# A change to a kernel

A Trainium2 kernel in Tile for eight cores. Each change is traced through the code before it is run; then its result is given, and at the end why.

## The inputs

From the reference program:

~~~python
D_MODEL = 1024
BATCH = 1
SEQ = 256
DEPTH = 2
GRID_W = 64
CTX_LEN = 256
BLOCK_Q = 128
RET_CHUNK = 128
ROPE_THETA = 10000.0
EPS = 1e-6
RET_HEADS = 8
RET_HEAD_DIM = 64
GQA_HEADS = 8
GQA_KV_HEADS = 2
GQA_HEAD_DIM = 64
GQA_GROUP = GQA_HEADS // GQA_KV_HEADS
MLA_HEADS = 8
MLA_Q_RANK = 384
MLA_KV_RANK = 256
MLA_NOPE = 64
MLA_ROPE = 32
MLA_V = 64
FFN_DIM = 2816
N_EXPERTS = 8
TOP_K = 2
EXPERT_DIM = 3584
RET_W = RET_HEADS * RET_HEAD_DIM
GQA_QW = GQA_HEADS * GQA_HEAD_DIM
GQA_KW = GQA_KV_HEADS * GQA_HEAD_DIM
L0_WIDTHS = (RET_W, RET_W, RET_W, RET_W, GQA_QW, GQA_KW, GQA_KW)
L0_IN = sum(L0_WIDTHS)
L0_SPLITS = tuple(int(v) for v in np.cumsum(L0_WIDTHS)[:-1])
L1_WIDTHS = (MLA_Q_RANK, MLA_KV_RANK, MLA_ROPE)
L1_IN = sum(L1_WIDTHS)
L1_SPLITS = tuple(int(v) for v in np.cumsum(L1_WIDTHS)[:-1])
kernel_name = "hybrid_retention_gqa_mla_moe_dit"
~~~

The reference program's inputs, by name, type and shape, before any split over the cores:

~~~text
x: bfloat16 [1, 256, 1024]
c: bfloat16 [1, 1024]
ctx: bfloat16 [1, 256, 1024]
c_ctx: bfloat16 [1024]
l0_ada_w: bfloat16 [1024, 6144]
l0_ada_b: bfloat16 [6144]
l0_norm1_g: bfloat16 [1024]
l0_norm2_g: bfloat16 [1024]
l0_w_in: bfloat16 [1024, 2816]
l0_ret_log_decay: bfloat16 [2, 8]
l0_q_norm_g: bfloat16 [64]
l0_k_norm_g: bfloat16 [64]
l0_w_out: bfloat16 [1024, 1024]
l0_ffn_w1: bfloat16 [1024, 2816]
l0_ffn_w3: bfloat16 [1024, 2816]
l0_ffn_w2: bfloat16 [2816, 1024]
l1_ada_w: bfloat16 [1024, 6144]
l1_ada_b: bfloat16 [6144]
l1_norm1_g: bfloat16 [1024]
l1_norm2_g: bfloat16 [1024]
l1_w_in: bfloat16 [1024, 672]
l1_q_lora_g: bfloat16 [384]
l1_kv_lora_g: bfloat16 [256]
l1_w_uq: bfloat16 [384, 768]
l1_w_ukv: bfloat16 [256, 1024]
l1_q_nope_g: bfloat16 [64]
l1_q_rope_g: bfloat16 [32]
l1_k_nope_g: bfloat16 [64]
l1_k_rope_g: bfloat16 [32]
l1_w_out: bfloat16 [512, 1024]
l1_router: bfloat16 [1024, 8]
l1_exp_w1: bfloat16 [8, 1024, 3584]
l1_exp_w3: bfloat16 [8, 1024, 3584]
l1_exp_w2: bfloat16 [8, 3584, 1024]
~~~

## The kernel

This version passes the check below. Parts that the changes do not touch are left out, as marked.

~~~python
import numpy as np
import concourse.bass as bass
from concourse import mybir
BF = mybir.dt.bfloat16
F32 = mybir.dt.float32
ACT = mybir.ActivationFunctionType
ALU = mybir.AluOpType
AX = mybir.AxisListType
GROUPS = [list(range(8))]
EPS = 1e-6
NE = 8
AXES = ("core_a", "core_b", "hbm")
DBG = None
def input_shard_spec():
    a = AXES
    return {
        "x": (None, a, None),
        "ctx": (None, a, None),
        "c": (None, a),
        "c_ctx": (a,),
        "l0_ada_w": (a, None),
        "l1_ada_w": (a, None),
# ... lines 23 to 29 left out
def rope_tables(rot_dim):
    n = 256
    row = np.repeat(np.arange(4), 64).astype(np.float32)
    col = np.tile(np.arange(64), 4).astype(np.float32)
    ad = rot_dim // 2
    inv = (10000.0 ** (-np.arange(0, ad, 2, dtype=np.float32) / ad)).astype(np.float32)
    ang = np.concatenate([row[:, None] * inv, col[:, None] * inv], axis=-1)
    return (np.repeat(np.cos(ang), 2, axis=1).astype(np.float32),
            np.repeat(np.sin(ang), 2, axis=1).astype(np.float32))
def kernel(tc, ins, outs):
    nc = tc.nc
    V, S, G, T, SP = nc.vector, nc.scalar, nc.gpsimd, nc.tensor, nc.sync
# ... lines 42 to 47 left out
    ENG = [mybir.EngineType.PE, mybir.EngineType.Activation, mybir.EngineType.DVE]
    pid = SP.partition_id()
    with tc.sbuf_pool(name="sb", bufs=1) as P, \
         tc.sbuf_pool(name="tmp", bufs=2) as TP, \
         tc.psum_pool(name="ps", bufs=1) as PS, \
         tc.manual_schedule(engines={mybir.EngineType.SP}):
        END = {"cc": 0, "xtok": 0, "vst": 0, "lgst": 0, "ada0": 1, "ada1": 1, "wqk": 1, "wtk": 1, "lg": 1, "grow": 1, "tcb": 1, "tsb": 1,
               "tmm": 5, "tkr": 4, "rtr": 6, "wo0": 2, "fw13": 3, "fw2": 3, "wi1": 4, "wuq": 5, "wukv": 5, "wo1": 6,
               "ccf": 0, "cth": 0, "ch": 0, "scf": 0, "sc": 1, "vt": 1, "lgn": 4, "paa": 0, "pab": 1, "pga": 0, "pgb": 1, "sma": 0, "smb": 1,
               "xT": 2, "hf": 0, "h1": 1, "hA": 1, "lgf": 1, "dist": 1, "dA": 1, "dB": 1, "dt1": 1, "dt2": 1, "lg256": 1, "lgn1": 1,
               "tC": 1, "tS": 1, "growf": 5, "rqT": 1, "rkT": 1, "tok": 1, "sg": 1, "q2": 1, "qs": 1, "qr": 1, "qn": 1, "qb": 1,
               "aqk": 1, "aqT": 1, "akT": 1, "sdx": 1, "sdc": 1, "cat": 1, "st6": 1, "mv": 1, "gv": 1, "grs": 1, "on": 1,
               "ganm": 1, "gap": 1, "gas": 1, "gar": 1, "oS": 1, "oR": 2, "x1": 4, "h2": 2, "hf2": 2, "hB": 3, "fa": 3, "fs": 3, "fr": 4,
               "x2": 6, "h3": 4, "hf3": 4, "lss": 4, "junk": 4, "lr": 4, "lat": 4, "kC": 4, "kS": 4, "krn": 4, "latf": 4, "latT": 5, "lA": 5,
               "nq": 5, "qro": 5, "mv1": 5, "nsq": 5, "rsq": 5, "nss": 5, "nr": 5, "gN": 5, "qC": 5, "qS": 5, "qcat": 5, "kn": 5, "qrs": 5,
               "mqT": 5, "mkT": 5, "manm": 5, "map": 5, "mas": 5, "mar": 5, "mo": 5, "moS": 6, "moR": 6, "h4f": 6, "h4": 6}
        CAP = 196 * 1024
        st = [0]
        placed = []
        def sb(shape, dt, name, end=None):
            n = 2 if dt == BF else 4
            for x in shape[1:]:
                n *= x
            n = (n + 31) // 32 * 32
            a, b = st[0], END.get(name, 8) if end is None else end
            off = 0
            for o, m, c, d in sorted(placed):
                if c <= b and a <= d and o < off + n and off < o + m:
                    off = o + m
            assert off + n <= CAP, (name, off, n)
            placed.append((off, n, a, b))
            return P.tile(shape, dt, name=name, tag=name, offset=off)
        bcount = [0]
        brange = [0, 8]
        def bank(dt=F32, at=None, n=1):
            if at is None:
                at = brange[0] + bcount[0] % (brange[1] - brange[0])
                bcount[0] += 1
            return PS.tile([128, n * (512 if dt == F32 else 1024)], dt, name=f"bank{at}", tag=f"bank{at}_{n}", offset=2048 * at)
        def dbg(name, ap):
            if DBG is not None:
                d = nc.dram_tensor("dbg_" + name, list(ap.shape), ap.dtype)
                nc.gpsimd.dma_start(out=d[:], in_=ap)
                DBG.append("dbg_" + name)
        def after(tile_elem, src_elem, eng=None):
            (eng or G).tensor_copy(tile_elem, src_elem)
        cc = sb([128, 2], BF, "cc")
        SP.dma_start(out=cc[:, 0:1], in_=ins["c"][0].unsqueeze(1))
        S.dma_start(out=cc[:, 1:2], in_=ins["c_ctx"][:].unsqueeze(1))
        ada0 = sb([128, 6144], BF, "ada0")
        SP.dma_start(out=ada0[:, 0:2048], in_=ins["l0_ada_w"][:, 0:2048])
        xtok = sb([64, 1024], BF, "xtok")
        SP.dma_start(out=xtok[0:32, :], in_=ins["x"][0])
        SP.dma_start(out=xtok[32:64, :], in_=ins["ctx"][0])
        vst = sb([128, 128], BF, "vst")
        SP.dma_start(out=vst[0:48, :], in_=ins["l0_ada_b"].rearrange("(a p) -> a p", p=128))
        SP.dma_start(out=vst[48:96, :], in_=ins["l1_ada_b"].rearrange("(a p) -> a p", p=128))
        for i, k in enumerate(("l0_norm1_g", "l0_norm2_g", "l1_norm1_g", "l1_norm2_g")):
            SP.dma_start(out=vst[96 + 8 * i:104 + 8 * i, :], in_=ins[k].rearrange("(a p) -> a p", p=128))
        lgst = sb([5, 128], BF, "lgst")
        SP.dma_start(out=lgst[0:3, :], in_=ins["l1_q_lora_g"].rearrange("(a p) -> a p", p=128))
        SP.dma_start(out=lgst[3:5, :], in_=ins["l1_kv_lora_g"].rearrange("(a p) -> a p", p=128))
        wqk = sb([128, 8, 128], BF, "wqk")
        wtk = sb([128, 8, 320], BF, "wtk")
        lg = sb([128, 2], BF, "lg")
        grow = sb([128, 320], BF, "grow")
        tcb = sb([128, 2, 64], F32, "tcb")
        tsb = sb([128, 2, 64], F32, "tsb")
# ... lines 116 to 119 left out
        def head_loads(dep):
# ... lines 121 to 128 left out
            SP.dma_start(out=wtk[:, :, 0:64], in_=win[:, :, bass.ds(pid * 64 + 1024, 64)])
            SP.dma_start(out=wtk[:, :, 64:128], in_=win[:, :, bass.ds(pid * 64 + 1536, 64)])
            SP.dma_start(out=ada0[:, 2048:6144], in_=ins["l0_ada_w"][:, 2048:6144])
            for i in range(2):
                SP.dma_start(out=lg[:, i:i + 1],
                             in_=ins["l0_ret_log_decay"][i:i + 1, bass.ds(pid, 1)].broadcast_to([128, 1]))
            o = 0
            for k, n in (("l0_q_norm_g", 64), ("l0_k_norm_g", 64), ("l1_q_nope_g", 64), ("l1_k_nope_g", 64),
                         ("l1_q_rope_g", 32), ("l1_k_rope_g", 32)):
# ... lines 138 to 144 left out
        G.affine_select(out=idf[:], in_=idf[:], pattern=[[-1, 128]], compare_op=ALU.is_equal, fill=0.0,
                        base=0, channel_multiplier=1)
        ident = sb([128, 128], BF, "ident")
# ... lines 148 to 150 left out
        zero1 = sb([128, 1], F32, "zero1")
        V.memset(zero1[:], 0.0)
        triU = sb([128, 128], BF, "triU")
        G.affine_select(out=triU[:], in_=one1[:], pattern=[[1, 128]], compare_op=ALU.is_gt, fill=0.0, base=0, channel_multiplier=-1)
        triE = sb([8, 3, 8], BF, "triE")
        G.affine_select(out=triE[:, 0:2, :], in_=one1[0:8, 0:16].rearrange("p (a e) -> p a e", a=2), pattern=[[0, 2], [1, 8]],
                        compare_op=ALU.is_gt, fill=0.0, base=0, channel_multiplier=-1)
        G.affine_select(out=triE[:, 2, :], in_=one1[0:8, 0:8], pattern=[[1, 8]],
                        compare_op=ALU.is_equal, fill=0.0, base=0, channel_multiplier=-1)
        iot = sb([128, 512], mybir.dt.float16, "iot")
# ... lines 161 to 163 left out
        I32 = mybir.dt.int32
        def rsqrt(dst, src):
            shp = list(src.shape)
            yi = TP.tile(shp, I32, name="yi", tag="yi")
            V.tensor_scalar(yi[:], src.bitcast(I32), 1, None, op0=ALU.logical_shift_right)
            V.tensor_scalar(yi[:], yi[:], -1.0, float(0x5f375a86), op0=ALU.mult, op1=ALU.add)
            y = yi[:].bitcast(F32)
            t = TP.tile(shp, F32, name="yt", tag="yt")
            for i in range(2):
                V.tensor_tensor(out=t[:], in0=y, in1=y, op=ALU.mult)
                V.scalar_tensor_tensor(t[:], t[:], -0.5, src, op0=ALU.mult, op1=ALU.mult)
                V.scalar_tensor_tensor(dst if i == 1 else y, t[:], 1.5, y, op0=ALU.add, op1=ALU.mult)
# ... lines 176 to 185 left out
        V.tensor_tensor(out=sc[:, 1, :], in0=scf[:], in1=sc[:, 0, :], op=ALU.subtract)
# ... lines 187 to 193 left out
        V.tensor_copy(lgn[:], pl[:, 0:5])
        def ada_part(rhs, psum, w, j0, j1):
            for j in range(j0, j1):
                T.matmul(psum[:, 4 * (j - j0):4 * (j - j0) + 4], lhsT=w[:, j * 128:(j + 1) * 128],
                         rhs=rhs[:].rearrange("p z t -> p (z t)"), start=True, stop=True)
        def allgather(dst, src, pattern):
            with tc.collective(replica_groups=GROUPS, shared_outs=[dst], sems=1) as cc_:
                (recv,) = cc_.sems
                n = cc_.remote_dma_broadcast_einops(dst, src, remote_sem=recv, repeat=pattern)
                cc_.wait_inc(recv, n, acquire=[dst])
        def alltoall(dst, src, pattern):
            with tc.collective(replica_groups=GROUPS, shared_outs=[dst], sems=1) as cc_:
                (recv,) = cc_.sems
                n = cc_.remote_dma_broadcast_einops(dst, src, remote_sem=recv, rearrange=pattern)
                cc_.wait_inc(recv, n, acquire=[dst])
        mod = [sb([128, 48, 2], F32, "mod0"), sb([128, 48, 2], F32, "mod1")]
        def ada_exchange(parts, tag, rhs):
            ncol = sum(2 * (p[3] - p[2]) for p in parts)
            pa = sb([128, ncol], F32, "pa" + tag)
# ... lines 213 to 220 left out
            pg = sb([128, 8, ncol], F32, "pg" + tag)
# ... lines 222 to 233 left out
        gsc = [[sb([128, 8, 2], F32, f"gsc{l}{i}") for i in range(2)] for l in range(2)]
        def mk_gain(l, i):
            j = 8 + 24 * i
            V.scalar_tensor_tensor(gsc[l][i][:], mod[l][:, j:j + 8, :], 1.0,
                                   vt[:, 96 + 16 * l + 8 * i:104 + 16 * l + 8 * i].unsqueeze(2).broadcast_to([128, 8, 2]),
                                   op0=ALU.add, op1=ALU.mult)
# ... lines 240 to 244 left out
        V.tensor_copy(xT[:], px[:, 0:512].rearrange("p (k t) -> p k t", t=64))
        def split(hi, lo, src):
            S.copy(hi, src)
            V.tensor_tensor(out=lo, in0=src, in1=hi, op=ALU.subtract)
        def norm_mod(dst, src, l, i, nt, tg, gain_first=True):
            sq = TP.tile([128, 8, nt], BF, name="sq" + tg, tag="sq")
            S.activation(sq[:], src, ACT.Square)
            pm = bank()
            for k in range(8):
                T.matmul(pm[:, 0:nt], lhsT=onesd[:], rhs=sq[:, k, :], start=(k == 0), stop=(k == 7))
            ms = TP.tile([128, nt], F32, name="ms" + tg, tag="ms")
            V.tensor_scalar(ms[:], pm[:, 0:nt], EPS, None, op0=ALU.add)
            r = TP.tile([128, nt], F32, name="r" + tg, tag="r")
            rsqrt(r[:], ms[:])
            xg = TP.tile([128, 8, nt], F32, name="xg" + tg, tag="t2k")
            s0 = mod[l][:, 24 * i:24 * i + 8, :]
            g0 = gsc[l][i][:]
            if nt == 64:
                v4 = lambda a: a.rearrange("p k (a t) -> p k a t", a=2)
                bc = lambda a: a.unsqueeze(3).broadcast_to([128, 8, 2, 32])
            else:
                v4 = lambda a: a
                bc = lambda a: a[:, :, 0:1].broadcast_to([128, 8, 32])
            rb = r[:].unsqueeze(1).broadcast_to([128, 8, nt])
            if gain_first:
                G.tensor_tensor(out=v4(xg[:]), in0=v4(src), in1=bc(g0), op=ALU.mult)
                V.tensor_tensor(out=xg[:], in0=xg[:], in1=rb, op=ALU.mult)
            else:
                V.tensor_tensor(out=xg[:], in0=src, in1=rb, op=ALU.mult)
                V.tensor_tensor(out=v4(xg[:]), in0=v4(xg[:]), in1=bc(g0), op=ALU.mult)
            V.tensor_tensor(out=v4(dst), in0=v4(xg[:]), in1=bc(s0), op=ALU.add)
        hf = sb([128, 8, 64], F32, "hf")
        h1 = sb([128, 2, 8, 64], BF, "h1")
        norm_mod(hf[:], xT[:], 0, 0, 64, "a", False)
        dbg("h1", hf[:])
        split(h1[:, 0], h1[:, 1], hf[:])
        hA = sb([128, 2, 8, 2, 8, 32], BF, "hA")
        with tc.collective(replica_groups=GROUPS, shared_outs=[hA[:]], sems=4) as cc_:
            for z in range(2):
                for a in range(2):
                    n = cc_.remote_dma_broadcast_einops(hA[:, z, :, a], h1[:, z, :, 32 * a:32 * a + 32], remote_sem=cc_.sems[2 * z + a],
                                                        repeat="R p k t -> S p k R t")
            for z in range(2):
                for a in range(2):
                    cc_.wait_inc(cc_.sems[2 * z + a], n, acquire=[hA[:, z, :, a]])
        ada1 = sb([128, 6144], BF, "ada1")
        SP.dma_start(out=ada1[:], in_=ins["l1_ada_w"][:])
        st[0] = 1
        wo0 = sb([128, 8, 1024], BF, "wo0")
        after(wo0[0:1, 0, 0:1], hA[0:1, 0, 0, 0, 0, 0:1])
        wo_v = ins["l0_w_out"]
        SP.dma_start(out=wo0[0:64, :, :], in_=wo_v[0:512, :].rearrange("(r p) n -> p r n", p=64))
        SP.dma_start(out=wo0[64:128, :, :], in_=wo_v[512:1024, :].rearrange("(r p) n -> p r n", p=64))
        fw13 = sb([128, 2, 8, 352], BF, "fw13")
        fw1, fw3 = fw13[:, 0], fw13[:, 1]
        SP.dma_start(out=fw1, in_=ins["l0_ffn_w1"].rearrange("(k p) n -> p k n", p=128))
        SP.dma_start(out=fw3, in_=ins["l0_ffn_w3"].rearrange("(k p) n -> p k n", p=128))
        fw2 = sb([128, 3, 1024], BF, "fw2")
        SP.dma_start(out=fw2[:, 0:2, :], in_=ins["l0_ffn_w2"][0:256, :].rearrange("(k p) n -> p k n", p=128))
        SP.dma_start(out=fw2[0:96, 2, :], in_=ins["l0_ffn_w2"][256:352, :])
        wi1 = sb([128, 8, 672], BF, "wi1")
        SP.dma_start(out=wi1[:], in_=ins["l1_w_in"].rearrange("(k p) n -> p k n", p=128))
        wuq = sb([128, 3, 96], BF, "wuq")
        SP.dma_start(out=wuq[:], in_=ins["l1_w_uq"].rearrange("(k p) n -> p k n", p=128)[:, :, bass.ds(pid * 96, 96)])
        wukv = sb([128, 2, 128], BF, "wukv")
        SP.dma_start(out=wukv[:], in_=ins["l1_w_ukv"].rearrange("(k p) n -> p k n", p=128)[:, :, bass.ds(pid * 128, 128)])
        SP.dma_start(out=tmm[:], in_=csm[:].rearrange("(t p) n -> p t n", p=128))
        SP.dma_start(out=tkr[0:32, :], in_=csm[bass.ds(pid * 32, 32), :])
        SP.dma_start(out=rtr[:], in_=ins["l1_router"].rearrange("(k p) e -> p k e", p=128))
# ... lines 314 to 341 left out
        V.tensor_tensor(out=dA[:], in0=dA[:], in1=t2[:], op=ALU.add)
# ... lines 343 to 345 left out
        V.tensor_tensor(out=dB[:], in0=t1[:], in1=t2[:], op=ALU.add)
# ... lines 347 to 352 left out
        for z in range(2):
# ... lines 354 to 356 left out
            V.tensor_copy(tC[:, 2:4, z, :], gz)
        def tok_lhs(hall, z, k, i):
            return hall[:, z, k].rearrange("p a r t -> p (a r t)")[:, 128 * i:128 * i + 128]
        pqk = bank()
        ZK = [(z, k) for z in range(2) for k in range(8)]
# ... lines 362 to 383 left out
        V.tensor_tensor(out=q2[:], in0=qk, in1=qk, op=ALU.mult)
# ... lines 385 to 390 left out
        V.tensor_tensor(out=qn[:], in0=qk, in1=qr[:].rearrange("p (i z) -> p i z", z=2).unsqueeze(3).broadcast_to([128, 4, 2, 64]),
                        op=ALU.mult)
        qb = sb([128, 2, 2, 64], F32, "qb")
        V.tensor_tensor(out=qb[:], in0=qn[:, 0:2], in1=tS[:], op=ALU.mult)
        V.tensor_tensor(out=qn[:], in0=qn[:], in1=tC[:], op=ALU.mult)
        aqk = sb([128, 4, 2, 64], F32, "aqk")
        pr_ = lambda a: a.rearrange("p i z (d e) -> p (i z) d e", e=2)
        V.tensor_tensor(out=pr_(aqk[:, 0:2])[:, :, :, 0], in0=pr_(qn[:, 0:2])[:, :, :, 0], in1=pr_(qb[:])[:, :, :, 1], op=ALU.subtract)
        V.tensor_tensor(out=pr_(aqk[:, 0:2])[:, :, :, 1], in0=pr_(qn[:, 0:2])[:, :, :, 1], in1=pr_(qb[:])[:, :, :, 0], op=ALU.add)
# ... lines 400 to 412 left out
        V.tensor_tensor(out=sdx[:].rearrange("p m n -> p (m n)"), in0=pA[:], in1=dA[:].rearrange("p m n -> p (m n)"), op=ALU.mult)
# ... lines 414 to 437 left out
        on = sb([128, 4, 64], F32, "on")
        for i in range(4):
            V.tensor_scalar(on[:, i, :], po[:, 64 * i:64 * i + 64], mv[:, i, 0:1], grs[:, i:i + 1], op0=ALU.subtract, op1=ALU.mult)
        V.tensor_tensor(out=cat[:, :, 0:64], in0=on[:], in1=sg[:], op=ALU.mult)
        def attend(qT, kT, vtile, nq, keys, oname, dt):
# ... lines 443 to 455 left out
            for i in range(nq):
                lo, hi = keys(i)
                n = hi - lo
                pT = bank(dt)
                for m in range(n):
                    T.transpose(pT[:, 128 * m:128 * m + 128], prob[:, i, 128 * m:128 * m + 128], ident[:] if dt == BF else idf[:])
                pTs = TP.tile([128, 512], dt, name=oname + "pt", tag="t2k")
                if i % 2 == 0:
                    V.tensor_copy(pTs[:, 0:128 * n], pT[:, 0:128 * n])
                else:
# ... lines 466 to 471 left out
        V.tensor_tensor(out=cat[:, :, 64:128], in0=pO[:, 0:256].rearrange("p (i d) -> p i d", d=64),
                        in1=rs[:].unsqueeze(2).broadcast_to([128, 4, 64]), op=ALU.mult)
# ... lines 474 to 477 left out
        oS = sb([128, 2, 8, 2, 32], BF, "oS")
        for a in range(2):
            split(oS[:, 0, :, a, :], oS[:, 1, :, a, :], pc[:, 256 * a:256 * a + 256].rearrange("p (s t) -> p s t", t=32))
        oR = sb([128, 2, 8, 64], BF, "oR")
        alltoall(oR[:], oS[:].rearrange("p z s a t -> p z s (a t)"), "R p z S f -> S p z R f")
        EW = []
        def load_expert(dep):
            e = len(EW)
            w1 = sb([128, 8, 448], BF, f"ew1_{e}", end=7 + 0.1 * e)
            w3 = sb([128, 8, 448], BF, f"ew3_{e}", end=7 + 0.1 * e)
            w2 = sb([128, 4, 1024], BF, f"ew2_{e}", end=7 + 0.1 * e)
            EW.append((w1, w3, w2))
            if dep is not None:
                after(w1[0:1, 0, 0:1], dep)
            SP.dma_start(out=w1[:], in_=ins["l1_exp_w1"][e].rearrange("(k p) n -> p k n", p=128))
            SP.dma_start(out=w3[:], in_=ins["l1_exp_w3"][e].rearrange("(k p) n -> p k n", p=128))
            SP.dma_start(out=w2[:, 0:3, :], in_=ins["l1_exp_w2"][e][0:384, :].rearrange("(k p) n -> p k n", p=128))
            SP.dma_start(out=w2[:, 3, :], in_=ins["l1_exp_w2"][e][320:448, :])
        st[0] = 2
        def gate_bc(l, j, nt):
            g = mod[l][:, 8 * j:8 * j + 8, :]
            if nt == 64:
                return g.unsqueeze(3).broadcast_to([128, 8, 2, 32])
            return g[:, :, 0:1].broadcast_to([128, 8, 32])
# ... lines 502 to 508 left out
        x1 = sb([128, 8, 64], F32, "x1")
        V.tensor_tensor(out=v4(x1[:]), in0=pw[:].rearrange("p (k a t) -> p k a t", a=2, t=32), in1=gate_bc(0, 2, 64), op=ALU.mult)
        V.tensor_tensor(out=x1[:], in0=x1[:], in1=xT[:], op=ALU.add)
        dbg("x1", x1[:])
        h2 = sb([128, 2, 8, 64], BF, "h2")
        hf2 = sb([128, 8, 64], F32, "hf2")
        norm_mod(hf2[:], x1[:], 0, 1, 64, "b")
        split(h2[:, 0], h2[:, 1], hf2[:])
        hB = sb([128, 8, 2, 8, 64], BF, "hB")
        allgather(hB[:].rearrange("p r z k t -> p r (z k t)"), h2[:].rearrange("p z k t -> p (z k t)"), "R p f -> S p R f")
        st[0] = 3
        for _ in range(3):
            load_expert(hB[0:1, 0, 0, 0, 0:1])
        fa = sb([128, 2, 3, 512], BF, "fa")
        for f, (f0, fn) in enumerate(((0, 128), (128, 128), (256, 96))):
# ... lines 524 to 526 left out
                T.matmul(p1[0:fn, :], lhsT=fw1[:, k, f0:f0 + fn], rhs=hB[:, :, z, k, :], start=(n == 0), stop=(n == 15))
            for n, (z, k) in enumerate(ZK):
                T.matmul(p3[0:fn, :], lhsT=fw3[:, k, f0:f0 + fn], rhs=hB[:, :, z, k, :], start=(n == 0), stop=(n == 15))
            th = TP.tile([128, 512], F32, name="th", tag="t2k")
            S.activation(th[0:fn, :], p1[0:fn, :], ACT.Tanh, scale=0.5)
            V.scalar_tensor_tensor(th[0:fn, :], th[0:fn, :], 1.0, p1[0:fn, :], op0=ALU.add, op1=ALU.mult)
            V.tensor_tensor(out=th[0:fn, :], in0=th[0:fn, :], in1=p3[0:fn, :], op=ALU.mult)
            S.copy(fa[0:fn, 0, f, :], th[0:fn, :])
            G.tensor_tensor(out=fa[0:fn, 1, f, :], in0=th[0:fn, :], in1=fa[0:fn, 0, f, :], op=ALU.subtract)
        fs = sb([128, 8, 2, 8, 64], BF, "fs")
        for j in range(8):
            pf = bank()
            for f, fn in enumerate((128, 128, 96)):
                for z in range(2):
                    T.matmul(pf[:], lhsT=fw2[0:fn, f, 128 * j:128 * j + 128], rhs=fa[0:fn, z, f, :],
                             start=(f == 0 and z == 0), stop=(f == 2 and z == 1))
            split(fs[:, :, 0, j, :], fs[:, :, 1, j, :], pf[:].rearrange("p (s t) -> p s t", t=64))
        fr = sb([128, 8, 2, 8, 64], BF, "fr")
        alltoall(fr[:].rearrange("p r z k t -> p r (z k t)"), fs[:].rearrange("p r z k t -> p r (z k t)"), "R p S f -> S p R f")
        wo1 = sb([64, 8, 1024], BF, "wo1")
        after(wo1[0:1, 0, 0:1], fr[0:1, 0, 0, 0, 0:1])
        SP.dma_start(out=wo1[:], in_=ins["l1_w_out"].rearrange("(r p) n -> p r n", p=64))
# ... lines 549 to 555 left out
        V.tensor_tensor(out=v4(x2[:]), in0=pz[:].rearrange("p (k a t) -> p k a t", a=2, t=32), in1=gate_bc(0, 5, 64), op=ALU.mult)
        V.tensor_tensor(out=x2[:], in0=x2[:], in1=x1[:], op=ALU.add)
        dbg("x2", x2[:])
        st[0] = 4
# ... lines 560 to 585 left out
        V.tensor_tensor(out=kC[:], in0=tkr[:, 0:32], in1=gkr, op=ALU.mult)
        V.tensor_tensor(out=kS[:], in0=tkr[:, 32:64], in1=gkr, op=ALU.mult)
# ... lines 588 to 591 left out
        V.tensor_tensor(out=ev(lat[:, 704:736], 0), in0=ev(krn[:, 0, :], 0), in1=ev(krn[:, 1, :], 1), op=ALU.subtract)
        V.tensor_tensor(out=ev(lat[:, 704:736], 1), in0=ev(krn[:, 0, :], 1), in1=ev(krn[:, 1, :], 0), op=ALU.add)
# ... lines 594 to 597 left out
        V.tensor_tensor(out=latf[:, 0:5, :], in0=pt6[:, 0:320].rearrange("p (k t) -> p k t", t=64),
                        in1=lgn[:].unsqueeze(2).broadcast_to([128, 5, 64]), op=ALU.mult)
# ... lines 600 to 715 left out
            for z in range(2):
                cc_.wait_inc(cc_.sems[z], n, acquire=[hT[:, z, :]])
        brange[:] = [4, 8]
        pu = [bank(at=f) for f in range(4)]
        for f in range(4):
            V.memset(pu[f][:], 0.0)
        rtf = sb([128, 8, 8], F32, "rtf")
        V.tensor_copy(rtf[:], rtr[:])
        plg = bank()
# ... lines 725 to 749 left out
        V.scalar_tensor_tensor(gm[:, 1, :], io8[:], ixf[:, 1:2], mk2[:], op0=ALU.is_equal, op1=ALU.add)
        warm = sb([32, 1], F32, "warm", end=6)
        S.activation(warm[:], dm[:], ACT.Silu)
        gA = sb([128, 2, 2, 8], F32, "gA", end=7)
        with tc.collective(replica_groups=GROUPS, shared_outs=[gA[:]], sems=2) as cc_:
            for z in range(2):
                n = cc_.remote_dma_broadcast_einops(gA[:, z].rearrange("p a e -> p (a e)"),
                                                    gm[16 * z:16 * z + 16].rearrange("p a e -> p (a e)"), remote_sem=cc_.sems[z],
                                                    repeat="R p f -> S (R p) f")
            for z in range(2):
                cc_.wait_inc(cc_.sems[z], n, acquire=[gA[:, z]])
        st[0] = 7
        mkb = sb([128, 2, 8], BF, "mkb", end=7)
        V.tensor_copy(mkb[:], gA[:, :, 1, :])
        pps = bank()
        pps2 = bank()
        pc8 = bank()
        for z in range(2):
            T.matmul(pc8[0:8, 0:1], lhsT=mkb[:, z, :], rhs=one1[:, 0:1], start=(z == 0), stop=(z == 1))
        cntB = sb([8, 128], BF, "cntB", end=7)
# ... lines 770 to 772 left out
        T.matmul(pps2[:, 0:16], lhsT=triU[:], rhs=mkb[:].rearrange("p z e -> p (z e)"), start=True, stop=False, skip_group_check=True)
        T.matmul(pps2[:, 8:16], lhsT=one1[:], rhs=mkb[:, 0, :], start=False, stop=True, skip_group_check=True)
        T.matmul(pps[:, 0:16], lhsT=cntB[:], rhs=triE[:, 0:2, :].rearrange("p z e -> p (z e)"), start=False, stop=True, skip_group_check=True)
        poff = bank()
        T.matmul(poff[0:1, 0:16], lhsT=cntB[:, 0:1], rhs=triE[:, 1:3, :].rearrange("p z e -> p (z e)"), start=True, stop=True)
        oi = sb([1, 16], I32, "oi", end=7)
        V.tensor_copy(oi[:, 0:8], poff[0:1, 0:8])
        V.tensor_scalar(oi[:, 8:16], poff[0:1, 8:16], 1.0, None, op0=ALU.max)
        pm1 = sb([128, 2, 8], F32, "pm1", end=7)
        V.scalar_tensor_tensor(pm1[:], pps[:, 0:16].rearrange("p (z e) -> p z e", z=2), 1.0, gA[:, :, 1, :], op0=ALU.add, op1=ALU.mult)
        s1 = sb([128, 2], F32, "s1_", end=7)
        s2 = sb([128, 2], F32, "s2_", end=7)
        V.tensor_reduce(s2[:], pm1[:], axis=AX.X, op=ALU.max)
        V.tensor_reduce(s1[:], pm1[:], axis=AX.X, op=ALU.add)
        V.tensor_tensor(out=s1[:], in0=s1[:], in1=s2[:], op=ALU.subtract)
# ... lines 788 to 793 left out
            oi[0:1, 8:16], engines=ENG, min_val=1, max_val=256,
            skip_runtime_bounds_check_because="an expert takes each of the 256 tokens at most once, clamped to 1")[1]
        xg = []
        for e in range(NE):
            Sel = TP.tile([128, 2, 256], BF, name="Sel", tag="Sel")
            for z in range(2):
                V.tensor_scalar(Sel[:, z, :], iot[:, 0:256], rk1[:, z, e:e + 1], None, op0=ALU.is_equal)
            T.move_shape([T.shape_register(e)], [[(1, cnts[e])]])
            S.move_shape([S.shape_register(e)], [[(1, cnts[e]), (256, 4)]])
            V.move_shape([V.shape_register(e)], [[(1, cnts[e]), (256, 4)]])
            xe = sb([128, 2, 4, 256], BF, f"xg{e}", end=7 + 0.1 * e)
            xg.append(xe)
            for h in range(2):
                pg = bank(at=4 + 2 * h, n=2)
                for k in range(4):
                    for z in range(2):
                        T.matmul(pg[:, 256 * k:256 * k + 256].shape_from_register(T.shape_register(e)),
# ... lines 811 to 816 left out
                    S.activation(o_, i_, ACT.Copy)
                else:
                    V.tensor_copy(o_, i_)
        gg = sb([128, 2, 8], F32, "gg", end=7)
        g1 = sb([128, 2], F32, "g1_", end=7)
        g2 = sb([128, 2], F32, "g2_", end=7)
        V.tensor_tensor(out=gg[:], in0=pm1[:], in1=s2[:].unsqueeze(2).broadcast_to([128, 2, 8]), op=ALU.is_equal)
        V.tensor_tensor(out=gg[:], in0=gg[:], in1=gA[:, :, 0, :], op=ALU.mult)
        V.tensor_reduce(g2[:], gg[:], axis=AX.X, op=ALU.add)
        V.tensor_reduce(g1[:], gA[:, :, 0, :], axis=AX.X, op=ALU.add)
        V.tensor_tensor(out=g1[:], in0=g1[:], in1=g2[:], op=ALU.subtract)
        SG = sb([128, 2, 2, 512], BF, "SG", end=7)
        for z in range(2):
            V.tensor_scalar(SG[:, 0, z, :], iot[:], s1[:, z:z + 1], g1[:, z:z + 1], op0=ALU.is_equal, op1=ALU.mult)
            V.tensor_scalar(SG[:, 1, z, :], iot[:], s2[:, z:z + 1], g2[:, z:z + 1], op0=ALU.is_equal, op1=ALU.mult)
        V.tensor_tensor(out=SG[:, 0], in0=SG[:, 0], in1=SG[:, 1], op=ALU.add)
        pst = bank(BF)
        for q in range(4):
            for z in range(2):
                T.transpose(pst[:, 256 * q + 128 * z:256 * q + 128 * z + 128], SG[:, 0, z, 128 * q:128 * q + 128], ident[:])
        SGT = sb([128, 4, 256], BF, "SGT")
        V.tensor_copy(SGT[:].rearrange("p q t -> p (q t)"), pst[:])
        py = [bank(at=4, n=2), bank(at=6, n=2)]
        V.memset(py[0][:], 0.0)
        S.copy(py[1][:], zero1[:].broadcast_to([128, 1024]))
        ys = [sb([128, 4, 768], BF, f"ys{i}") for i in range(2)]
        th = [sb([128, 256], F32, f"eth{i}", end=7.9) for i in range(4)]
        ea = [sb([128, 4, 256], BF, f"ea{i}", end=7.9) for i in range(2)]
        for i in range(2):
            G.memset(ea[i][0:64, 3, :], 0.0)
        def sreg(e):
            return T.shape_register(e)
        def up(e):
            w1, w3, w2 = EW[e]
            for f in range(4):
                c = (0, 128, 256, 320)[f]
                lo = 64 if f == 3 else 0
                for z, w in ((0, w1), (1, w3)):
                    for k in range(8):
                        T.matmul(pu[f][:, 256 * z:256 * z + 256].shape_from_register(sreg(e)), lhsT=w[:, k, c:c + 128],
                                 rhs=xg[e][:, k // 4, k % 4, :].shape_from_register(sreg(e)), start=(k == 0), stop=(k == 7))
                S.activation(th[f][lo:128, :], pu[f][lo:128, 0:256], ACT.Silu)
                V.tensor_tensor(out=ea[e % 2][lo:128, f, :], in0=th[f][lo:128, :], in1=pu[f][lo:128, 256:512], op=ALU.mult)
        def down(e):
            w1, w3, w2 = EW[e]
            for k in range(8):
                c = 256 * (k % 4)
                for f in range(4):
                    T.matmul(py[k // 4][:, c:c + 256].shape_from_register(sreg(e)), lhsT=w2[:, f, 128 * k:128 * k + 128],
                             rhs=ea[e % 2][:, f, :].shape_from_register(sreg(e)), start=(f == 0), stop=(f == 3))
            S.copy(ys[0][:, :, bass.ds(offs[e], 256)], py[0][:].rearrange("p (k s) -> p k s", k=4))
            V.tensor_copy(ys[1][:, :, bass.ds(offs[e], 256)], py[1][:].rearrange("p (k s) -> p k s", k=4))
            st[0] = 7 + 0.1 * (e + 1)
            if len(EW) < NE:
                load_expert(None)
        up(0)
        for e in range(1, NE):
            up(e)
            down(e - 1)
        down(NE - 1)
        st[0] = 8
        ysT = sb([128, 4, 1024], BF, "ysT")
        for q in range(4):
# ... lines 880 to 917 left out
~~~

## The check

Each version is built for the chip and then run in the instruction-level simulator with its race detector on. The run must end, and the outputs must be finite and agree with the reference within bounds. A version can fail by a data race, a semaphore race, a deadlock, NaN or inf, wrong values, a read of memory that it has not written, or a refusal by the build. The simulator fills memory that was never written with NaN and refuses most reads of bytes that still belong to an earlier tile. Tile gives a tile its slot at its first write; tiles of one tag take their slots in the order in which the code first writes them, while other ready work may be reordered; a deadlock over slots is found when the kernel is built. The race detector takes semaphore waits and drains, with what follows from them, as order. Queue order serves between TensorE's matmuls and transposes, except in the row-tile case below; on another engine it does not order a compute instruction's write after an earlier compute instruction's read, whatever the distance. It also counts as data races, when nothing orders them, two engines on one PSUM bank and 32-partition quadrant, reads included; two matmuls from different row tiles of one tiling mode into one bank and quadrant; and two Pool instructions in which different Q7 cores both read or both write the same 16 partitions, the cores being counted from each operand's start partition. A wait on an engine's compute instruction covers its earlier compute instructions. Most reads of SBUF or PSUM bytes last written under another tensor's name are refused, padding included.

## Change 1, to the kernel above

~~~diff
--- before.py
+++ after.py
@@ -48,7 +48,6 @@
     ENG = [mybir.EngineType.PE, mybir.EngineType.Activation, mybir.EngineType.DVE]
     pid = SP.partition_id()
     with tc.sbuf_pool(name="sb", bufs=1) as P, \
-         tc.sbuf_pool(name="tmp", bufs=2) as TP, \
          tc.psum_pool(name="ps", bufs=1) as PS, \
          tc.manual_schedule(engines={mybir.EngineType.SP}):
         END = {"cc": 0, "xtok": 0, "vst": 0, "lgst": 0, "ada0": 1, "ada1": 1, "wqk": 1, "wtk": 1, "lg": 1, "grow": 1, "tcb": 1, "tsb": 1,
@@ -57,26 +56,44 @@
                "xT": 2, "hf": 0, "h1": 1, "hA": 1, "lgf": 1, "dist": 1, "dA": 1, "dB": 1, "dt1": 1, "dt2": 1, "lg256": 1, "lgn1": 1,
                "tC": 1, "tS": 1, "growf": 5, "rqT": 1, "rkT": 1, "tok": 1, "sg": 1, "q2": 1, "qs": 1, "qr": 1, "qn": 1, "qb": 1,
                "aqk": 1, "aqT": 1, "akT": 1, "sdx": 1, "sdc": 1, "cat": 1, "st6": 1, "mv": 1, "gv": 1, "grs": 1, "on": 1,
-               "ganm": 1, "gap": 1, "gas": 1, "gar": 1, "oS": 1, "oR": 2, "x1": 4, "h2": 2, "hf2": 2, "hB": 3, "fa": 3, "fs": 3, "fr": 4,
+               "ganm": 1, "gap": 1, "gas": 1, "gar": 1, "oS": 1, "oR": 2, "x1": 4, "h2": 2, "hf2": 2, "hB": 3, "fa": 3, "fs": 3.5, "fr": 4,
                "x2": 6, "h3": 4, "hf3": 4, "lss": 4, "junk": 4, "lr": 4, "lat": 4, "kC": 4, "kS": 4, "krn": 4, "latf": 4, "latT": 5, "lA": 5,
                "nq": 5, "qro": 5, "mv1": 5, "nsq": 5, "rsq": 5, "nss": 5, "nr": 5, "gN": 5, "qC": 5, "qS": 5, "qcat": 5, "kn": 5, "qrs": 5,
                "mqT": 5, "mkT": 5, "manm": 5, "map": 5, "mas": 5, "mar": 5, "mo": 5, "moS": 6, "moR": 6, "h4f": 6, "h4": 6}
-        CAP = 196 * 1024
+        CAP = 207 * 1024
         st = [0]
         placed = []
+        ESTART = [3, 3, 3, 3, 5, 6, 7.1, 7.2]
+        ESLOT = [0, 1, 2, 3, 4, 5, 0, 1]
+        EBYTES = 7168 + 7168 + 8192
+        for e in range(NE):
+            placed.append((CAP - EBYTES * (ESLOT[e] + 1), EBYTES, ESTART[e], 7 + 0.1 * e))
         def sb(shape, dt, name, end=None):
             n = 2 if dt == BF else 4
             for x in shape[1:]:
                 n *= x
             n = (n + 31) // 32 * 32
             a, b = st[0], END.get(name, 8) if end is None else end
-            off = 0
-            for o, m, c, d in sorted(placed):
-                if c <= b and a <= d and o < off + n and off < o + m:
-                    off = o + m
-            assert off + n <= CAP, (name, off, n)
+            busy = sorted((o, m) for o, m, c, d in placed if c <= b and a <= d)
+            if b <= 2:
+                off = CAP - n
+                for o, m in sorted(busy, key=lambda t: -(t[0] + t[1])):
+                    if o < off + n and off < o + m:
+                        off = o - n
+                off = off // 32 * 32
+            else:
+                off = 0
+                for o, m in busy:
+                    if o < off + n and off < o + m:
+                        off = o + m
+            if not (0 <= off and off + n <= CAP): print("FAIL", name, n, a, b, [x for x in sorted(placed) if x[2] <= b and a <= x[3]])
+            assert 0 <= off and off + n <= CAP, (name, off, n)
             placed.append((off, n, a, b))
             return P.tile(shape, dt, name=name, tag=name, offset=off)
+        nt_ = [0]
+        def tmp(shape, dt, name):
+            nt_[0] += 1
+            return sb(shape, dt, f"{name}_{nt_[0]}", end=st[0])
         bcount = [0]
         brange = [0, 8]
         def bank(dt=F32, at=None, n=1):
@@ -99,6 +116,10 @@
         xtok = sb([64, 1024], BF, "xtok")
         SP.dma_start(out=xtok[0:32, :], in_=ins["x"][0])
         SP.dma_start(out=xtok[32:64, :], in_=ins["ctx"][0])
+        lg = sb([128, 2], BF, "lg")
+        for i in range(2):
+            SP.dma_start(out=lg[:, i:i + 1],
+                         in_=ins["l0_ret_log_decay"][i:i + 1, bass.ds(pid, 1)].broadcast_to([128, 1]))
         vst = sb([128, 128], BF, "vst")
         SP.dma_start(out=vst[0:48, :], in_=ins["l0_ada_b"].rearrange("(a p) -> a p", p=128))
         SP.dma_start(out=vst[48:96, :], in_=ins["l1_ada_b"].rearrange("(a p) -> a p", p=128))
@@ -109,7 +130,6 @@
         SP.dma_start(out=lgst[3:5, :], in_=ins["l1_kv_lora_g"].rearrange("(a p) -> a p", p=128))
         wqk = sb([128, 8, 128], BF, "wqk")
         wtk = sb([128, 8, 320], BF, "wtk")
-        lg = sb([128, 2], BF, "lg")
         grow = sb([128, 320], BF, "grow")
         tcb = sb([128, 2, 64], F32, "tcb")
         tsb = sb([128, 2, 64], F32, "tsb")
@@ -129,9 +149,6 @@
             SP.dma_start(out=wtk[:, :, 0:64], in_=win[:, :, bass.ds(pid * 64 + 1024, 64)])
             SP.dma_start(out=wtk[:, :, 64:128], in_=win[:, :, bass.ds(pid * 64 + 1536, 64)])
             SP.dma_start(out=ada0[:, 2048:6144], in_=ins["l0_ada_w"][:, 2048:6144])
-            for i in range(2):
-                SP.dma_start(out=lg[:, i:i + 1],
-                             in_=ins["l0_ret_log_decay"][i:i + 1, bass.ds(pid, 1)].broadcast_to([128, 1]))
             o = 0
             for k, n in (("l0_q_norm_g", 64), ("l0_k_norm_g", 64), ("l1_q_nope_g", 64), ("l1_k_nope_g", 64),
                          ("l1_q_rope_g", 32), ("l1_k_rope_g", 32)):
@@ -164,11 +181,11 @@
         I32 = mybir.dt.int32
         def rsqrt(dst, src):
             shp = list(src.shape)
-            yi = TP.tile(shp, I32, name="yi", tag="yi")
+            yi = tmp(shp, I32, "yi")
             V.tensor_scalar(yi[:], src.bitcast(I32), 1, None, op0=ALU.logical_shift_right)
             V.tensor_scalar(yi[:], yi[:], -1.0, float(0x5f375a86), op0=ALU.mult, op1=ALU.add)
             y = yi[:].bitcast(F32)
-            t = TP.tile(shp, F32, name="yt", tag="yt")
+            t = tmp(shp, F32, "yt")
             for i in range(2):
                 V.tensor_tensor(out=t[:], in0=y, in1=y, op=ALU.mult)
                 V.scalar_tensor_tensor(t[:], t[:], -0.5, src, op0=ALU.mult, op1=ALU.mult)
@@ -247,16 +264,16 @@
             S.copy(hi, src)
             V.tensor_tensor(out=lo, in0=src, in1=hi, op=ALU.subtract)
         def norm_mod(dst, src, l, i, nt, tg, gain_first=True):
-            sq = TP.tile([128, 8, nt], BF, name="sq" + tg, tag="sq")
+            sq = tmp([128, 8, nt], BF, "sq" + tg)
             S.activation(sq[:], src, ACT.Square)
             pm = bank()
             for k in range(8):
                 T.matmul(pm[:, 0:nt], lhsT=onesd[:], rhs=sq[:, k, :], start=(k == 0), stop=(k == 7))
-            ms = TP.tile([128, nt], F32, name="ms" + tg, tag="ms")
+            ms = tmp([128, nt], F32, "ms" + tg)
             V.tensor_scalar(ms[:], pm[:, 0:nt], EPS, None, op0=ALU.add)
-            r = TP.tile([128, nt], F32, name="r" + tg, tag="r")
+            r = tmp([128, nt], F32, "r" + tg)
             rsqrt(r[:], ms[:])
-            xg = TP.tile([128, 8, nt], F32, name="xg" + tg, tag="t2k")
+            xg = tmp([128, 8, nt], F32, "xg" + tg)
             s0 = mod[l][:, 24 * i:24 * i + 8, :]
             g0 = gsc[l][i][:]
             if nt == 64:
@@ -278,17 +295,18 @@
         norm_mod(hf[:], xT[:], 0, 0, 64, "a", False)
         dbg("h1", hf[:])
         split(h1[:, 0], h1[:, 1], hf[:])
+        ada1 = sb([128, 6144], BF, "ada1")
         hA = sb([128, 2, 8, 2, 8, 32], BF, "hA")
         with tc.collective(replica_groups=GROUPS, shared_outs=[hA[:]], sems=4) as cc_:
             for z in range(2):
                 for a in range(2):
                     n = cc_.remote_dma_broadcast_einops(hA[:, z, :, a], h1[:, z, :, 32 * a:32 * a + 32], remote_sem=cc_.sems[2 * z + a],
                                                         repeat="R p k t -> S p k R t")
+            after(ada1[0:1, 0:1], h1[0:1, 1, 7, 63:64])
+            SP.dma_start(out=ada1[:], in_=ins["l1_ada_w"][:])
             for z in range(2):
                 for a in range(2):
                     cc_.wait_inc(cc_.sems[2 * z + a], n, acquire=[hA[:, z, :, a]])
-        ada1 = sb([128, 6144], BF, "ada1")
-        SP.dma_start(out=ada1[:], in_=ins["l1_ada_w"][:])
         st[0] = 1
         wo0 = sb([128, 8, 1024], BF, "wo0")
         after(wo0[0:1, 0, 0:1], hA[0:1, 0, 0, 0, 0, 0:1])
@@ -459,7 +477,7 @@
                 pT = bank(dt)
                 for m in range(n):
                     T.transpose(pT[:, 128 * m:128 * m + 128], prob[:, i, 128 * m:128 * m + 128], ident[:] if dt == BF else idf[:])
-                pTs = TP.tile([128, 512], dt, name=oname + "pt", tag="t2k")
+                pTs = tmp([128, 512], dt, oname + "pt")
                 if i % 2 == 0:
                     V.tensor_copy(pTs[:, 0:128 * n], pT[:, 0:128 * n])
                 else:
@@ -483,9 +501,10 @@
         EW = []
         def load_expert(dep):
             e = len(EW)
-            w1 = sb([128, 8, 448], BF, f"ew1_{e}", end=7 + 0.1 * e)
-            w3 = sb([128, 8, 448], BF, f"ew3_{e}", end=7 + 0.1 * e)
-            w2 = sb([128, 4, 1024], BF, f"ew2_{e}", end=7 + 0.1 * e)
+            o = CAP - EBYTES * (ESLOT[e] + 1)
+            w1 = P.tile([128, 8, 448], BF, name=f"ew1_{e}", tag=f"ew1_{e}", offset=o)
+            w3 = P.tile([128, 8, 448], BF, name=f"ew3_{e}", tag=f"ew3_{e}", offset=o + 7168)
+            w2 = P.tile([128, 4, 1024], BF, name=f"ew2_{e}", tag=f"ew2_{e}", offset=o + 14336)
             EW.append((w1, w3, w2))
             if dep is not None:
                 after(w1[0:1, 0, 0:1], dep)
@@ -517,7 +536,7 @@
         hB = sb([128, 8, 2, 8, 64], BF, "hB")
         allgather(hB[:].rearrange("p r z k t -> p r (z k t)"), h2[:].rearrange("p z k t -> p (z k t)"), "R p f -> S p R f")
         st[0] = 3
-        for _ in range(3):
+        for _ in range(4):
             load_expert(hB[0:1, 0, 0, 0, 0:1])
         fa = sb([128, 2, 3, 512], BF, "fa")
         for f, (f0, fn) in enumerate(((0, 128), (128, 128), (256, 96))):
@@ -527,7 +546,7 @@
                 T.matmul(p1[0:fn, :], lhsT=fw1[:, k, f0:f0 + fn], rhs=hB[:, :, z, k, :], start=(n == 0), stop=(n == 15))
             for n, (z, k) in enumerate(ZK):
                 T.matmul(p3[0:fn, :], lhsT=fw3[:, k, f0:f0 + fn], rhs=hB[:, :, z, k, :], start=(n == 0), stop=(n == 15))
-            th = TP.tile([128, 512], F32, name="th", tag="t2k")
+            th = tmp([128, 512], F32, "th")
             S.activation(th[0:fn, :], p1[0:fn, :], ACT.Tanh, scale=0.5)
             V.scalar_tensor_tensor(th[0:fn, :], th[0:fn, :], 1.0, p1[0:fn, :], op0=ALU.add, op1=ALU.mult)
             V.tensor_tensor(out=th[0:fn, :], in0=th[0:fn, :], in1=p3[0:fn, :], op=ALU.mult)
@@ -541,6 +560,7 @@
                     T.matmul(pf[:], lhsT=fw2[0:fn, f, 128 * j:128 * j + 128], rhs=fa[0:fn, z, f, :],
                              start=(f == 0 and z == 0), stop=(f == 2 and z == 1))
             split(fs[:, :, 0, j, :], fs[:, :, 1, j, :], pf[:].rearrange("p (s t) -> p s t", t=64))
+        st[0] = 3.5
         fr = sb([128, 8, 2, 8, 64], BF, "fr")
         alltoall(fr[:].rearrange("p r z k t -> p r (z k t)"), fs[:].rearrange("p r z k t -> p r (z k t)"), "R p S f -> S p R f")
         wo1 = sb([64, 8, 1024], BF, "wo1")
@@ -716,9 +736,6 @@
             for z in range(2):
                 cc_.wait_inc(cc_.sems[z], n, acquire=[hT[:, z, :]])
         brange[:] = [4, 8]
-        pu = [bank(at=f) for f in range(4)]
-        for f in range(4):
-            V.memset(pu[f][:], 0.0)
         rtf = sb([128, 8, 8], F32, "rtf")
         V.tensor_copy(rtf[:], rtr[:])
         plg = bank()
@@ -750,7 +767,7 @@
         V.scalar_tensor_tensor(gm[:, 1, :], io8[:], ixf[:, 1:2], mk2[:], op0=ALU.is_equal, op1=ALU.add)
         warm = sb([32, 1], F32, "warm", end=6)
         S.activation(warm[:], dm[:], ACT.Silu)
-        gA = sb([128, 2, 2, 8], F32, "gA", end=7)
+        gA = sb([128, 2, 2, 8], F32, "gA", end=7.3)
         with tc.collective(replica_groups=GROUPS, shared_outs=[gA[:]], sems=2) as cc_:
             for z in range(2):
                 n = cc_.remote_dma_broadcast_einops(gA[:, z].rearrange("p a e -> p (a e)"),
@@ -758,12 +775,16 @@
                                                     repeat="R p f -> S (R p) f")
             for z in range(2):
                 cc_.wait_inc(cc_.sems[z], n, acquire=[gA[:, z]])
+        pu = [bank(at=f) for f in range(4)]
+        pgy = [bank(at=4, n=2), bank(at=6, n=2)]
+        for f in range(4):
+            V.memset(pu[f][:], 0.0)
+        S.copy(pgy[0][:], zero1[:].broadcast_to([128, 1024]))
+        S.copy(pgy[1][:], zero1[:].broadcast_to([128, 1024]))
         st[0] = 7
         mkb = sb([128, 2, 8], BF, "mkb", end=7)
         V.tensor_copy(mkb[:], gA[:, :, 1, :])
-        pps = bank()
-        pps2 = bank()
-        pc8 = bank()
+        pps, pps2, pc8, poff = pu
         for z in range(2):
             T.matmul(pc8[0:8, 0:1], lhsT=mkb[:, z, :], rhs=one1[:, 0:1], start=(z == 0), stop=(z == 1))
         cntB = sb([8, 128], BF, "cntB", end=7)
@@ -773,15 +794,14 @@
         T.matmul(pps2[:, 0:16], lhsT=triU[:], rhs=mkb[:].rearrange("p z e -> p (z e)"), start=True, stop=False, skip_group_check=True)
         T.matmul(pps2[:, 8:16], lhsT=one1[:], rhs=mkb[:, 0, :], start=False, stop=True, skip_group_check=True)
         T.matmul(pps[:, 0:16], lhsT=cntB[:], rhs=triE[:, 0:2, :].rearrange("p z e -> p (z e)"), start=False, stop=True, skip_group_check=True)
-        poff = bank()
         T.matmul(poff[0:1, 0:16], lhsT=cntB[:, 0:1], rhs=triE[:, 1:3, :].rearrange("p z e -> p (z e)"), start=True, stop=True)
         oi = sb([1, 16], I32, "oi", end=7)
         V.tensor_copy(oi[:, 0:8], poff[0:1, 0:8])
         V.tensor_scalar(oi[:, 8:16], poff[0:1, 8:16], 1.0, None, op0=ALU.max)
-        pm1 = sb([128, 2, 8], F32, "pm1", end=7)
+        pm1 = sb([128, 2, 8], F32, "pm1", end=7.3)
         V.scalar_tensor_tensor(pm1[:], pps[:, 0:16].rearrange("p (z e) -> p z e", z=2), 1.0, gA[:, :, 1, :], op0=ALU.add, op1=ALU.mult)
-        s1 = sb([128, 2], F32, "s1_", end=7)
-        s2 = sb([128, 2], F32, "s2_", end=7)
+        s1 = sb([128, 2], F32, "s1_", end=7.3)
+        s2 = sb([128, 2], F32, "s2_", end=7.3)
         V.tensor_reduce(s2[:], pm1[:], axis=AX.X, op=ALU.max)
         V.tensor_reduce(s1[:], pm1[:], axis=AX.X, op=ALU.add)
         V.tensor_tensor(out=s1[:], in0=s1[:], in1=s2[:], op=ALU.subtract)
@@ -794,17 +814,18 @@
             oi[0:1, 8:16], engines=ENG, min_val=1, max_val=256,
             skip_runtime_bounds_check_because="an expert takes each of the 256 tokens at most once, clamped to 1")[1]
         xg = []
-        for e in range(NE):
-            Sel = TP.tile([128, 2, 256], BF, name="Sel", tag="Sel")
-            for z in range(2):
-                V.tensor_scalar(Sel[:, z, :], iot[:, 0:256], rk1[:, z, e:e + 1], None, op0=ALU.is_equal)
+        Sels = [sb([128, 2, 256], BF, f"Sel{i}", end=7) for i in range(3)]
+        def gather(e):
+            Sel = Sels[e % 3]
+            V.tensor_scalar(Sel[:, 0, :], iot[:, 0:256], rk1[:, 0, e:e + 1], None, op0=ALU.is_equal)
+            G.tensor_scalar(Sel[:, 1, :], iot[:, 0:256], rk1[:, 1, e:e + 1], None, op0=ALU.is_equal)
             T.move_shape([T.shape_register(e)], [[(1, cnts[e])]])
             S.move_shape([S.shape_register(e)], [[(1, cnts[e]), (256, 4)]])
             V.move_shape([V.shape_register(e)], [[(1, cnts[e]), (256, 4)]])
             xe = sb([128, 2, 4, 256], BF, f"xg{e}", end=7 + 0.1 * e)
             xg.append(xe)
             for h in range(2):
-                pg = bank(at=4 + 2 * h, n=2)
+                pg = pgy[h]
                 for k in range(4):
                     for z in range(2):
                         T.matmul(pg[:, 256 * k:256 * k + 256].shape_from_register(T.shape_register(e)),
@@ -817,30 +838,30 @@
                     S.activation(o_, i_, ACT.Copy)
                 else:
                     V.tensor_copy(o_, i_)
-        gg = sb([128, 2, 8], F32, "gg", end=7)
-        g1 = sb([128, 2], F32, "g1_", end=7)
-        g2 = sb([128, 2], F32, "g2_", end=7)
-        V.tensor_tensor(out=gg[:], in0=pm1[:], in1=s2[:].unsqueeze(2).broadcast_to([128, 2, 8]), op=ALU.is_equal)
-        V.tensor_tensor(out=gg[:], in0=gg[:], in1=gA[:, :, 0, :], op=ALU.mult)
-        V.tensor_reduce(g2[:], gg[:], axis=AX.X, op=ALU.add)
-        V.tensor_reduce(g1[:], gA[:, :, 0, :], axis=AX.X, op=ALU.add)
-        V.tensor_tensor(out=g1[:], in0=g1[:], in1=g2[:], op=ALU.subtract)
-        SG = sb([128, 2, 2, 512], BF, "SG", end=7)
-        for z in range(2):
-            V.tensor_scalar(SG[:, 0, z, :], iot[:], s1[:, z:z + 1], g1[:, z:z + 1], op0=ALU.is_equal, op1=ALU.mult)
-            V.tensor_scalar(SG[:, 1, z, :], iot[:], s2[:, z:z + 1], g2[:, z:z + 1], op0=ALU.is_equal, op1=ALU.mult)
-        V.tensor_tensor(out=SG[:, 0], in0=SG[:, 0], in1=SG[:, 1], op=ALU.add)
-        pst = bank(BF)
-        for q in range(4):
-            for z in range(2):
-                T.transpose(pst[:, 256 * q + 128 * z:256 * q + 128 * z + 128], SG[:, 0, z, 128 * q:128 * q + 128], ident[:])
         SGT = sb([128, 4, 256], BF, "SGT")
-        V.tensor_copy(SGT[:].rearrange("p q t -> p (q t)"), pst[:])
-        py = [bank(at=4, n=2), bank(at=6, n=2)]
-        V.memset(py[0][:], 0.0)
-        S.copy(py[1][:], zero1[:].broadcast_to([128, 1024]))
+        def gate_matrix():
+            gg = sb([128, 2, 8], F32, "gg", end=7.3)
+            g1 = sb([128, 2], F32, "g1_", end=7.3)
+            g2 = sb([128, 2], F32, "g2_", end=7.3)
+            G.tensor_tensor(out=gg[:], in0=pm1[:], in1=s2[:].unsqueeze(2).broadcast_to([128, 2, 8]), op=ALU.is_equal)
+            G.tensor_tensor(out=gg[:], in0=gg[:], in1=gA[:, :, 0, :], op=ALU.mult)
+            V.tensor_reduce(g2[:], gg[:], axis=AX.X, op=ALU.add)
+            V.tensor_reduce(g1[:], gA[:, :, 0, :], axis=AX.X, op=ALU.add)
+            V.tensor_tensor(out=g1[:], in0=g1[:], in1=g2[:], op=ALU.subtract)
+            SG = sb([128, 2, 512], BF, "SG", end=7.3)
+            SGb = sb([128, 2, 512], BF, "SGb", end=7.3)
+            for z in range(2):
+                G.tensor_scalar(SG[:, z, :], iot[:], s1[:, z:z + 1], g1[:, z:z + 1], op0=ALU.is_equal, op1=ALU.mult)
+                G.tensor_scalar(SGb[:, z, :], iot[:], s2[:, z:z + 1], g2[:, z:z + 1], op0=ALU.is_equal, op1=ALU.mult)
+            G.tensor_tensor(out=SG[:], in0=SG[:], in1=SGb[:], op=ALU.add)
+            pst = pu[3][:].bitcast(BF)
+            for q in range(4):
+                for z in range(2):
+                    T.transpose(pst[:, 256 * q + 128 * z:256 * q + 128 * z + 128], SG[:, z, 128 * q:128 * q + 128], ident[:])
+            S.copy(SGT[:].rearrange("p q t -> p (q t)"), pst)
+        py = pgy
         ys = [sb([128, 4, 768], BF, f"ys{i}") for i in range(2)]
-        th = [sb([128, 256], F32, f"eth{i}", end=7.9) for i in range(4)]
+        th = [sb([128, 256], BF, f"eth{i}", end=7.9) for i in range(4)]
         ea = [sb([128, 4, 256], BF, f"ea{i}", end=7.9) for i in range(2)]
         for i in range(2):
             G.memset(ea[i][0:64, 3, :], 0.0)
@@ -869,10 +890,16 @@
             st[0] = 7 + 0.1 * (e + 1)
             if len(EW) < NE:
                 load_expert(None)
+        for e in range(4):
+            gather(e)
         up(0)
+        for e in range(4, NE):
+            gather(e)
         for e in range(1, NE):
             up(e)
             down(e - 1)
+            if e == 3:
+                gate_matrix()
         down(NE - 1)
         st[0] = 8
         ysT = sb([128, 4, 1024], BF, "ysT")
~~~

### Trace

1. The diff, hunk by hunk.
 - Pool `tmp` (TP) is removed.
 - `CAP` goes from 196 to 207 KiB, `fs` ends at 3.5, and six fixed expert slots are pre-placed. `sb` packs tiles ending by stage 2 from the top. `tmp()` makes uniquely named tiles ending at the current stage.
 - The `lg` loads move earlier.
 - `rsqrt`, `norm_mod`, `pTs` and the FFN's `th` use `tmp`.
 - `ada1` is loaded inside the hA collective, behind an `after` on `h1`.
 - `load_expert` uses explicit offsets, and four experts load at stage 3. `st` becomes 3.5 before `fr`.
 - `pu` is allocated after the gA collective. `pgy` (banks 4-5 and 6-7) is zeroed there. `pps, pps2, pc8, poff = pu`.
 - `gA`, `pm1`, `s1`, `s2` end at 7.3.
 - `gather(e)` uses three `Sels`, with one half written by Pool, and `pgy`.
 - `gate_matrix()` runs at e == 3, much of it on Pool, transposing into `pu[3]`. `py = pgy`. `eth` becomes bf16.

2. Expert slots. `EBYTES` = 7168 + 7168 + 8192 = 22528. w1 is 8*448*2 = 7168 and w2 is 4*1024*2 = 8192, so offsets +7168 and +14336 fit. Six slots take 135168 of 211968 bytes, leaving 76800 below. Slot 0 holds expert 0, then expert 6. `load_expert(None)` for 6 follows `down(0)`, the last reader of `EW[0]`, if six are loaded before. Expert 7 follows `down(1)` into slot 1. Does the printed code load six before stage 7? It loads four; the calls for 4 and 5 would be in the lines left out of 560-715. `ESTART` says stages 5 and 6, which cannot be checked from print.

3. Can top-packed tiles hit the slots? A tile with `b <= 2` is dead before the first `ESTART` of 3, and its last readers precede the loads in code. Overlapping storage under explicit offsets was already how successive `sb` tiles shared bytes. Closed as far as printed.

4. Total capacity. 207 KiB is 211968 bytes; the Trainium skill's SBUF page gives about 208 KiB usable, about 212,800, so about 800 remain.
 Stage 7 below the slots: eight `xg` at 4096 = 32768; two `ys` at 6144 = 12288; `eth` 2048; `ea` 4096; `SGT` 2048; `Sels` 3072. That is 56320. Printed constants and `mod` add a few KiB, and unseen tiles such as `hT` more. About 20 KiB is left for them.
 Stage 3 has 211968 - 90112 = 121856. `hB` 16384, `fs` 16384, `fw13` 11264, `wi1` 10752, `fw2` 6144, `fa` 6144, three `th` 6144 and `x1` 2048 make 75264. No shortage shows.

5. Lifetimes at 7.3. `down(2)` sets `st[0] = 7 + 0.1 * 3`. Were that above the literal 7.3, new tiles could land on `gA`. 0.1*3 exceeds 0.3 by about 5e-17, while the spacing near 7 is about 9e-16. The double 7.3 lies 1.8e-16 below 7.3, so the sum is about 2.2e-16 from it, inside half a spacing. It rounds to 7.3, and `gg`, `SG`, `SGb` avoid `gA`, `pm1`, `s1`, `s2`. All `gather` calls run at stage 7, before any `down`, so `Sels` ending at 7 are valid. `xg0` ends at 7.0 and `up(0)` reads it at 7.

6. `ada1`. `after(ada1[0:1, 0:1], h1[0:1, 1, 7, 63:64])` reads the last element of the lo half, written by `split`. The DMA then overwrites `ada1` under a tracked write-after-write. Could `ada1` lie on live bytes? Its interval [0,1] excludes every earlier stage-0 tile, and `hA`, placed later, avoids it. Could it block the collective? The copy waits only on `h1`, which the broadcast also needs, and the load waits on none of this collective's data arrivals. No cycle. The `lg` load is only earlier; its tile precedes it.

7. `pu` as scratch. V memsets banks 0-3; `pc8`, `pps2` and `poff` then use small columns. `pps` ends with `start=False`, and its opener is in lines 770-772, left out. The copies and `pm1` read these before `up(0)` rewrites them, and the same tile names give the dependencies. `up` writes only `cnts[e]` columns but Silu reads all 256: in `up(0)` the remainder is memset zeros or finite counts. No unwritten read.

8. `pgy`. `S.copy` writes all 1024 columns of both tiles, after the earlier `bank()` users of 4-7 in code. In `gather(0)` h = 0 takes banks 4-5 and h = 1 takes 6-7; `gather(1)` waits for the evacuating copies, and so on to 7. Those reads use the S and V shape registers, `[(1, cnts[e]), (256, 4)]`. `up(0)` between gathers 3 and 4 touches only banks 0-3 and register 0, already set; registers 4-7 are set before `up(4)`. `down(0)` then writes `pgy`, and columns beyond the count hold finite gather data. Does that reach the output? `ys` takes 256 columns from `offs[e]`, and the next expert overwrites the tail from `offs[e+1]`. After the last expert the tail lies past 512, while SGT covers 512 slots. Closed.

9. `Sels`. For e = 0, 1, 2, then 3 reusing slot 0: V writes half 0 and Pool half 1, both from SBUF `iot` and `rk1`, from partition 0. The PE reads release the slot. Pool touches no PSUM, and every Pool operand here starts at partition 0, so the cores keep their own partitions. VectorE and Pool contending for ports only delays one.

10. `gate_matrix` on `pu[3]`. `pst = pu[3][:].bitcast(BF)` views 512 fp32 words as 1024 bf16. Eight transposes of 128 columns end at 768 + 128 + 128 = 1024, exactly one bank. Input and output are both bf16; runs are even and aligned, as the skill's PSUM page requires for transposes. That a size-changing bitcast widens the last dimension is assumed; the printed bitcasts keep size.
 Order: `up(3)`'s S and V readers of `pu[3]` precede the transposes, and `S.copy(SGT, pst)` precedes `up(4)`'s writes; same tile, so tracked.

11. Does the residue in `pu[3]` make NaN? `up(4)` leaves columns past its count holding pairs of bf16 gates read as fp32. The upper half is a finite gate or zero, so the word is finite or subnormal; Silu and the product stay finite. `down(4)` streams only counted columns. With `start=True` at k = 0, used columns are overwritten. No fault.

12. `eth` in bf16. The V multiply takes bf16 SBUF and fp32 PSUM with one PSUM input, which is legal. It adds one rounding before `ea`, already bf16. Small against a weight path in bf16.

13. `SG` and `SGb`: Pool writes both, then adds in place elementwise; the dependencies are named tiles. `SGT` is first read in the tail, after e == 3. `gg` uses Pool for is_equal and mult, with fp32 SBUF operands.

14. Removed TP: every printed `TP.tile` is replaced. A surviving use in left-out lines would stop the build, but the diff shows none. The `tmp` tiles are read only within their function or loop body, in one stage. Fewer `bank()` calls shift the later rotation, and tail banks wait on the last `down`.

15. Weighing. No certain fault emerged. The riskiest access is Silu reading the bf16 residue of `pu[3]`, closed by finite gates and by `shape_from_register(sreg(e))` in `down`. The remaining risks are unseen expert loads, space in the omitted stages, and the bitcast. The forecast is that the version passes.

Verdict before the run: it passes the check (chance of passing: 78 in 100).

### Result

The version was refused by the build.

~~~text
AssertionError: tensor_tensor on nc.gpsimd: is_equal with in0 dt.float32, in1 dt.float32 and out dt.float32 has no Pool-engine datapath: with a floating-point out the Pool engine runs only pow, or add, subtract and mult on floating-point inputs (neuron-cc: NCC_IBIR766 "the Pool engine only supports pow/add/subtract/mult for float TensorTensor", or NCC_IXCG966 / NCC_IXCG083 when in0 is a 32- or 64-bit integer); use nc.vector.tensor_tensor
~~~

## Trying a fix

The message says that a Pool `tensor_tensor` with float output runs only pow, or add, subtract and mult on float inputs; it names `is_equal` with float32 `in0`, `in1` and `out`. That is the line in `gate_matrix` that compares `pm1` with the broadcast `s2` into `gg`, all three F32. The change moved it from V to G, and step 13 accepted it. A repair can put this comparison on an engine that has it, and VectorE ran it before the change. The Pool `tensor_tensor` lines after it use mult and add, as does the FFN's subtract, so they stay. The `is_equal` lines on G in `gather` are `tensor_scalar`, outside the quoted rule, and all eight calls were traced before `gate_matrix` raised this error.

~~~diff
--- before.py
+++ after.py
@@ -844,5 +844,5 @@
             g1 = sb([128, 2], F32, "g1_", end=7.3)
             g2 = sb([128, 2], F32, "g2_", end=7.3)
-            G.tensor_tensor(out=gg[:], in0=pm1[:], in1=s2[:].unsqueeze(2).broadcast_to([128, 2, 8]), op=ALU.is_equal)
+            V.tensor_tensor(out=gg[:], in0=pm1[:], in1=s2[:].unsqueeze(2).broadcast_to([128, 2, 8]), op=ALU.is_equal)
             G.tensor_tensor(out=gg[:], in0=gg[:], in1=gA[:, :, 0, :], op=ALU.mult)
             V.tensor_reduce(g2[:], gg[:], axis=AX.X, op=ALU.add)
~~~

The comparison returns to VectorE, and the Pool multiply on `gg` waits for it through the tile. No tile, offset or PSUM bank moves, so space is unchanged. The refusal stopped tracing inside `gate_matrix`, so later lines are untested: the two-operation Pool `tensor_scalar`, the widening bitcast of `pu[3]`, the sixth and seventh expert loads, and the tail. Races in the whole version are also untested. These weigh more than the edit, but a pass is likelier. Chance of passing: 66 in 100.

The patched version passed the check.

The run confirms that the comparison was the only line refused and that the rest passes with it on `nc.vector`; the patched version was not run on a chip. The patch cures the fault and gives up only Pool's share of that comparison. The forecast lists "the sixth and seventh expert loads" as untested, but `down(0)`, `down(1)` and `down(2)`, with whatever `load_expert(None)` calls they make, were traced before `gate_matrix()`; what was untested was how those loads run.

## Why change 1 failed

The rule comes from the build's own message: Pool's `tensor_tensor` with a floating-point output has a short list of operations, and a comparison is not on it. The rule goes by engine, instruction form, operation and dtype, so the refusal comes while `gate_matrix()` is traced at `e == 3`, and neither scheduling nor data enters into it. Before the change, the line's place on `V` protected it.

On a chip. The build refuses this version, so no program exists and nothing reaches a chip.

The trace in hindsight. Step 13 went wrong. It says "`gg` uses Pool for is_equal and mult, with fp32 SBUF operands" and stops there: memory and dtype were noted, and the operation's legality on Pool was assumed. The kernel before the change offered a contrast: its printed Pool `tensor_tensor` calls use `mult` and `subtract`, while `is_equal` in that form stands on `V`; on Pool, compares appear as `compare_op` of `affine_select`. That contrast marks the line as unproven but does not state the limit.

Step 9 likewise accepted Pool's `is_equal` in `tensor_scalar` on partitions and memory alone. The patched version keeps those lines on Pool and passes, so there only the reasoning was short. Step 15's list of remaining risks, unseen expert loads, space and the bitcast, omits engine legality; none of the three stopped the patched version.

To carry over. When a change puts a `tensor_tensor` on Pool, check its `op` as well as its memory and dtypes: with a floating-point out, the build accepts on Pool only pow, or add, subtract and mult on floating-point inputs, so a compare such as `is_equal` with such an out is refused there and belongs on `nc.vector`, as the message advises.
